# A change to a kernel

A Trainium2 kernel in Tile. Each change is traced through the code before it is run; then its result is given, and at the end why.

## The inputs

From the reference program:

~~~python
D_MODEL = 1024
BATCH = 1
SEQ = 512
DEPTH = 1
MIX_WIDTH = D_MODEL
S5_WIDTH = D_MODEL // 4
S5_GROUP_DIM = 16
S5_GROUPS = S5_WIDTH // S5_GROUP_DIM
S5_STATE = 64
SSD_INNER = MIX_WIDTH - S5_WIDTH
SSD_HEAD_DIM = 64
SSD_HEADS = SSD_INNER // SSD_HEAD_DIM
SSD_GROUPS = 4
SSD_HPG = SSD_HEADS // SSD_GROUPS
SSD_STATE = 128
SSD_CONV = 4
SSD_CHUNK = 128
SSD_CONV_DIM = SSD_INNER + 2 * SSD_GROUPS * SSD_STATE
IN_COLS = S5_WIDTH + SSD_INNER + SSD_CONV_DIM + SSD_HEADS
MEM_LEN = 256
XA_HEADS = 4
XA_HEAD_DIM = D_MODEL // XA_HEADS
D_FF = 256 * ((8 * D_MODEL // 3 + 255) // 256)
FFN_CONV = 3
NORM_EPS = 1e-6
CHUNK = 64
Q_BLOCK = 128
MIX_WIDTH_2 = D_MODEL
HG_WIDTH = MIX_WIDTH_2 // 2
HG_HEADS = 4
HG_DK = HG_WIDTH // HG_HEADS
FOX_WIDTH = MIX_WIDTH_2 - HG_WIDTH
FOX_HEADS = 8
FOX_DH = FOX_WIDTH // FOX_HEADS
IN_COLS_2 = 4 * HG_WIDTH + 3 * FOX_WIDTH + FOX_HEADS
N_EXPERT_GROUPS = 4
EXPERTS_PER_GROUP = 4
N_EXPERTS = N_EXPERT_GROUPS * EXPERTS_PER_GROUP
def setup_inputs(seed=0):
    out = dict(first_inputs(seed))
    for name, value in second_inputs(seed + 1).items():
        if name != "x":
            out[name + "_2"] = value
    return out
def setup_inputs(seed=0):
    import zlib
    import numpy as np
    out = dict(_drawn_inputs(seed))
    spreads = {}
    factors = {'s5_lambda_re': 8.0,
     's5_b_re': 3.371,
     's5_b_im': 2.96,
     's5_c_re': 4.027,
     's5_c_im': 2.936,
     'ssd_d': 3.092,
     'xa_norm_w': 6.327,
     'mem_norm_w': 5.215,
     'ffn_norm_w': 2.782,
     'ffn_conv_b': 4.276,
     'hg_norm_2': 4.115,
     'fox_norm_2': 3.467,
     'ffn_norm_2': 2.912,
     'b_group_2': 2.969,
     'b_expert_2': 6.669,
     'final_norm_2': 2.729}
    for name, (base, spread) in spreads.items():
        noise = np.random.default_rng([zlib.crc32(name.encode()), seed]).standard_normal(out[name].shape)
        drawn = base * np.exp(spread * noise) if base else spread * noise
        out[name] = __import__('jax').numpy.asarray(drawn.astype(out[name].dtype))
    for name, factor in factors.items():
        out[name] = (out[name] * factor).astype(out[name].dtype)
    return out
~~~

## The kernel

This version passes the check below. Parts that the changes do not touch are left out, as marked.

~~~python
import math
from contextlib import ExitStack
import concourse.bass as bass
import concourse.tile as tile
from concourse import mybir
F32 = mybir.dt.float32
F32R = mybir.dt.float32r
BF16 = mybir.dt.bfloat16
I32 = mybir.dt.int32
U32 = mybir.dt.uint32
AF = mybir.ActivationFunctionType
OP = mybir.AluOpType
# ... lines 13 to 15 left out
P = 128
T = 512
NT = 4
D = 1024
KD = 8
EPS = 1e-6
NEG = -1e30
def dap(t, off, dims):
    return bass.AP(tensor=t.tensor, offset=t.offset + off, ap=dims)
class Split:
    def __init__(s, hi, lo):
        s.hi, s.lo = hi, lo
class Back:
    def __init__(s):
        s.q = []
    def add(s, gen):
        s.q.append(gen)
    def adv(s, n):
        for _ in range(n):
            if not s.q:
                return
            try:
                next(s.q[0])
            except StopIteration:
                s.q.pop(0)
    def drain(s):
        while s.q:
            s.adv(1)
class Kern:
    def __init__(s, ctx, tc, A, out, dbg=None):
        s.ctx, s.tc, s.nc, s.A, s.out = ctx, tc, tc.nc, A, out
# ... lines 47 to 51 left out
    def pool(s, name, bufs=1, side=None, space=None, ctx=None):
        kw = {}
        if space is not None:
            kw["space"] = space
        if side is not None:
            kw["side"] = side
        return (ctx or s.ctx).enter_context(s.tc.tile_pool(name=name, bufs=bufs, **kw))
    def consts(s):
# ... lines 60 to 64 left out
        s.ident = c.tile([P, P], F32, name="ident")
        nc.vector.tensor_scalar(s.ident, jp, 0.0, None, op0=OP.is_equal)
# ... lines 67 to 77 left out
        nc.vector.tensor_scalar(s.neg_gt, jp, 0.0, NEG, op0=OP.is_gt, op1=OP.mult)
    def bcast(s, pool, src, off, n, name):
# ... lines 80 to 94 stand in the diff
        n = kk * cols
        hv = hi[:, :n].rearrange("p (k c) -> p k c", k=kk)
        lv = lo[:, :n].rearrange("p (k c) -> p k c", k=kk)
# ... lines 98 to 105 stand in the diff
        mm(ps, a.hi[asl], b.lo[bsl], start=False, stop=False)
        mm(ps, a.lo[asl], b.hi[bsl], start=False, stop=last)
    def rstd(s, ss, n, width, pool):
        nc = s.nc
        v = pool.tile([P, n], F32, name="rs_v")
        nc.vector.tensor_scalar(v, ss, 1.0 / width, EPS, op0=OP.mult, op1=OP.add)
# ... lines 112 to 125 left out
    def put_split(s, ps, hi, lo):
        s.nc.scalar.activation(hi, ps, AF.Copy)
        s.nc.vector.tensor_sub(lo, ps, hi.bitcast(F32))
    def transposes(s, src, k0, nk, dst, tt, dk=None):
        nc = s.nc
        dk = k0 if dk is None else dk
        ps = s.ptr.tile([P, 512], F32, name="tr")
# ... lines 133 to 135 left out
        sl = (slice(None), slice(dk, dk + nk), slice(tt * P, (tt + 1) * P))
        if isinstance(dst, Split):
            s.put_split(pv, dst.hi[sl], dst.lo[sl])
        else:
            nc.vector.tensor_copy(dst[sl], pv)
    def norm_T(s, x, gain, dst, tt):
# ... lines 142 to 144 left out
        for k0 in (0, 4):
            s.transposes(h, k0, 4, dst, tt)
    def new_hT(s, pool, name="hT", n=KD):
# ... lines 148 to 193 stand in the diff
            return pool.tile([P] + shape, F32, name=nm)
        y = t("sp_y")
        nc.scalar.activation(y, ax, AF.Exp, scale=-1.0)
# ... lines 197 to 211 left out
    def s5_params(s, pc, po):
        nc, A = s.nc, s.A
# ... lines 214 to 216 left out
        ld = pc.tile([8, 2], F32, name="s5_ld")
# ... lines 218 to 230 left out
        ps = s.ptr.tile([P, 512], F32, name="tr")
# ... lines 232 to 327 left out
        pg = pc.tile([P, 2, 8, 8], F32, name="s5_pg")
# ... lines 329 to 347 left out
        kk = pc.tile([P, 16, P], F32, name="s5_kk", tag="s5_B8")
# ... lines 349 to 375 left out
        xt = pc.tile([P, 8, 16, 8], F32, name="s5_xt")
# ... lines 377 to 392 left out
                ps = s.ptr.tile([P, 512], F32, name="tr")
# ... lines 394 to 417 left out
        nc, A = s.nc, s.A
        V = nc.vector
        ud = s.s5ud
        U = pu.tile([P, 16, 64], F32, name="s5_U")
# ... lines 422 to 437 left out
        t1 = pu.tile([P, 2, 8, 8], F32, name="s5_t1")
# ... lines 439 to 518 left out
        nc, A = s.nc, s.A
# ... lines 520 to 535 left out
        ps = s.psm.tile([P, 512], F32, name="sm")
# ... lines 537 to 540 left out
        cs = pd.tile([P, 2, 4, 12], F32, name="ssd_cs")
# ... lines 542 to 553 left out
        ps = s.psm.tile([P, 512], F32, name="sm")
        L = pl.tile([P, 3, P], F32, name="ssd_L", bufs=3)
        sl = slice(c * P, (c + 1) * P)
# ... lines 557 to 567 left out
    def ssd_main(s, pl, zs, mixT):
# ... lines 569 to 571 left out
        for c in range(4):
# ... lines 573 to 578 left out
                pt = s.ptr.tile([P, 512], F32, name="tr")
# ... lines 580 to 612 left out
            if c < 3:
                nx = pl.tile([P, 12, 64], F32, name="ssd_S", bufs=2)
                for half in range(2):
                    hs = slice(half * 6, half * 6 + 6)
# ... lines 617 to 638 left out
    def rows_T(s, pool, specs, name):
# ... lines 640 to 642 left out
        for src, off, k in specs:
            nc.gpsimd.dma_start(r[n:n + k, :], dap(src, off, [[P, k], [1, P]]))
            n += k
        ps = s.ptr.tile([P, 512], F32, name="tr")
        nc.tensor.transpose(ps[:, :n], r[:n, :], s.ident[:n, :n])
        cols = pool.tile([P, n], F32, name=name)
        nc.vector.tensor_copy(cols, ps[:, :n])
        return cols
    def mixer1(s):
        nc, A = s.nc, s.A
        V = nc.vector
        LD = 2828
# ... lines 655 to 657 left out
        hT = s.new_hT(s.hA)
        with ExitStack() as xc:
            xp = s.pool("x1", ctx=xc, side="right")
            x = xp.tile([P, NT, D], F32, name="x")
            for tt in range(NT):
                nc.sync.dma_start(x[:, tt], dap(A["x"], tt * P * D, [[D, P], [1, D]]))
            g = s.bcast(s.gain, A["mix_norm_w"], 0, D, "gain")
            s.cols1 = s.rows_T(s.cp, [(A["ssd_conv_w"], 0, 56), (A["ssd_conv_b"], 0, 14), (A["s5_d"], 0, 2),
# ... lines 666 to 672 stand in the diff
        pc = s.pool("s5c", ctx=pc_ctx, side="right")
        s.uT = po.tile([P, 2, 512], F32, name="uT")
        s.s5ud = s.dram.tile([256, 512], F32, name="s5_ud")
        def ev_u(m, ps):
            uP = s.tmp.tile([P, 512], F32, name="uP", tag="h")
            nc.scalar.activation(uP.rearrange("p (b a) -> p a b", b=8),
# ... lines 679 to 686 stand in the diff
                s.mm3(psd[:, tt * 12:tt * 12 + 12], hT, (slice(None), k, slice(tt * P, tt * P + P)),
                      wdt, (slice(None), k), k == 0, k == KD - 1)
        pd = s.pool("ssdd", ctx=ctx)
        for _ in s.ssd_dt(pd, psd[:, :48].rearrange("p (a b) -> p a b", a=4)):
            pass
        bg.add(s.s5_params(pc, po))
# ... lines 693 to 695 left out
        def conv(j, ps, dst):
            y = s.tmp.tile([P, 512], F32, name="cv", tag="h")
            nc.scalar.activation(y, ps, AF.Identity, scale=cw[:, 42 + j:43 + j], bias=cw[:, 56 + j:57 + j])
            for i in (1, 2, 3):
                V.scalar_tensor_tensor(y[:, i:], ps[:, :512 - i], cw[:, (3 - i) * 14 + j:(3 - i) * 14 + j + 1],
                                       y[:, i:], op0=OP.mult, op1=OP.add)
            nc.scalar.activation(dst, y, AF.Silu)
        def ev_bc(j0):
            def f(m, ps):
                j = j0 + m
                conv(j, ps, s.BT[:, j - 6] if j < 10 else s.CT[:, j - 10])
            return f
        def ev_x(j0):
# ... lines 709 to 714 stand in the diff
                nc.scalar.activation(s.xtok[:, :, (j0 + m) * P:(j0 + m + 1) * P],
                                     pt.rearrange("p (c t) -> p c t", c=4), AF.Copy)
            return f
        for j0 in (6, 8, 10, 12, 0, 2, 4):
            if j0 == 0:
                bg.drain()
                pc_ctx.close()
                pu_ctx = ExitStack()
                pu = s.pool("s5u", ctx=pu_ctx, side="right")
                xb2 = s.pool("xbc2", ctx=ctx)
# ... lines 725 to 746 stand in the diff
        po_ctx.close()
        s.kvp = s.pool("kv", ctx=s.kv_ctx, side="right")
        with ExitStack() as c2:
# ... lines 750 to 752 left out
            for _ in s.ssd_main(pl, s.zs, mixT):
# ... lines 754 to 756 left out
        return mixT
    def mem_kv(s, pm):
        nc, A = s.nc, s.A
        g = s.bcast(s.gain, A["mem_norm_w"], 0, D, "gain")
        memT = pm.tile([P, KD, 256], F32, name="memT")
        for tt in range(2):
            x = s.tmp.tile([P, D], F32, name="memx", tag="h")
            nc.sync.dma_start(x, dap(A["mem"], tt * P * D, [[D, P], [1, D]]))
            s.norm_T(x, g, memT, tt)
# ... lines 766 to 772 stand in the diff
                    nc.tensor.matmul(ps[:, :256], w[:, k, m * P:(m + 1) * P], memT[:, k], start=k == 0, stop=k == KD - 1)
                nc.scalar.activation(s.KT[:, 2 * u + m], ps[:, :256], AF.Copy)
# ... lines 775 to 781 stand in the diff
                        nc.tensor.matmul(pss[tt], memT[:, kg, tt * P:tt * P + P], w[:, k], start=kg == 0, stop=kg == 7)
            for tt in range(2):
                nc.scalar.activation(s.Vt[:, tt, half * 512:half * 512 + 512], pss[tt], AF.Copy)
    def xa_head(s, pool, h, q, oT):
        nc = s.nc
        V = nc.vector
        p = pool.tile([P, NT, 256], F32, name="xa_p", bufs=2)
        sm = s.stat.tile([P, NT], F32, name="xa_sum")
        nm = s.stat.tile([P, NT], F32, name="xa_nm")
        sc = 1.0 / 16.0
        for t2 in range(2):
            ps = s.psm.tile([P, 512], F32, name="sm")
            for i in range(2):
                tt = 2 * t2 + i
                for j in range(2):
                    nc.tensor.matmul(ps[:, i * 256:i * 256 + 256], q[:, j, tt * P:tt * P + P], s.KT[:, 2 * h + j],
                                     start=j == 0, stop=j == 1)
            n2 = nm[:, 2 * t2:2 * t2 + 2]
            V.tensor_reduce(n2, ps.rearrange("p (a b) -> p a b", a=2), AX.X, OP.max, negate=True)
            V.tensor_scalar_mul(n2, n2, sc)
            for i in range(2):
                tt = 2 * t2 + i
                nc.scalar.activation(p[:, tt], ps[:, i * 256:i * 256 + 256], AF.Exp, scale=sc, bias=nm[:, tt:tt + 1],
                                     accum_out=sm[:, tt:tt + 1])
            yield
        rs = s.stat.tile([P, NT], F32, name="xa_rs")
        V.reciprocal(rs, sm)
        pT = pool.tile([P, 2, T], F32, name="xa_pT", bufs=2)
        for tt in range(NT):
            V.tensor_scalar_mul(p[:, tt], p[:, tt], rs[:, tt:tt + 1])
        for j in range(2):
            ps = s.ptr.tile([P, 512], F32, name="tr")
            for tt in range(NT):
                nc.tensor.transpose(ps[:, tt * P:tt * P + P], p[:, tt, j * P:(j + 1) * P], s.ident)
            nc.scalar.activation(pT[:, j], ps, AF.Copy)
            yield
        for i in range(2):
            ps = s.psm.tile([P, 512], F32, name="sm")
            for j in range(2):
                nc.tensor.matmul(ps, s.Vt[:, j, h * 256 + i * P:h * 256 + i * P + P], pT[:, j], start=j == 0, stop=j == 1)
            s.put_split(ps, oT.hi[:, 2 * h + i], oT.lo[:, 2 * h + i])
            yield
    def normer(s, gain_src, dst):
        g = s.bcast(s.gain, gain_src, 0, D, "gain")
# ... lines 826 to 843 stand in the diff
        nc, A = s.nc, s.A
        V = nc.vector
        LD, F, NF = 5632, 2816, 22
        c = ExitStack()
        pa = s.pool("act", ctx=c)
# ... lines 849 to 855 stand in the diff
                    nc.scalar.activation(y, ps, AF.Identity, scale=cw[:, 44 + f:45 + f], bias=cw[:, 66 + f:67 + f])
                    for d in (1, 2):
                        w = (2 - d) * NF + f
                        V.scalar_tensor_tensor(y[:, d:], ps[:, :512 - d], cw[:, w:w + 1], y[:, d:],
                                               op0=OP.mult, op1=OP.add)
# ... lines 861 to 867 stand in the diff
            g = k // KD
            if (half, g) not in cur:
                n = min(KD, NF - g * KD)
                a = s.new_hT(s.hA if (half + g) % 2 == 0 else s.hB)
                for i in range(n):
                    s.put_split(act[:, g * KD + i], a.hi[:, i], a.lo[:, i])
                cur[half, g] = a
            return cur[half, g]
        g1 = s.bcast(pa, A["final_norm_w"], 0, D, "gain1")
        g2 = s.bcast(s.gain, A["attn_norm_2"], 0, D, "gain")
        hT = []
        def after(tt):
            if not hT:
                hT.append(s.new_hT(s.hA))
            x = s.x[:, tt]
            r = s.row_rstd(x, D)
# ... lines 884 to 905 stand in the diff
        c2 = s.cols2
# ... lines 907 to 927 left out
            s.hg_mask[l] = m
# ... lines 929 to 937 stand in the diff
        k = pt.tile([P, T], F32, name="hg_k", bufs=2)
        nc.scalar.activation(k, f, AF.Copy, scale=-1.0, bias=1.0)
        b = pt.tile([P, T], F32, name="hg_b", bufs=2)
        V.tensor_tensor_scan(b, s.hg_rst, lf, 0.0, OP.mult, OP.add)
        yield
        ps = s.psm.tile([P, 512], F32, name="sm")
        for tt in range(NT):
            sl = slice(tt * P, tt * P + P)
            nc.tensor.matmul(ps[:, sl], k[:, sl], q[:, sl], start=True, stop=True)
        V.tensor_mul(PT[:, h], ps.rearrange("p (a b) -> p a b", a=NT), s.ident[:, None, :].to_broadcast([P, NT, P]))
        yield
        for l in range(6, -1, -1):
            m = 1 << l
            sh = [P, T // (2 * m), m]
            def halves(t):
# ... lines 953 to 965 left out
            for tt in range(NT):
                sl = slice(tt * P, tt * P + P)
# ... lines 968 to 981 left out
        ps = s.ptr.tile([P, 512], F32, name="tr")
        for tt in range(3):
# ... lines 984 to 986 left out
    def hgrn_out(s, pool, PT, kd, qx, el, v, gs, mixT):
# ... lines 988 to 990 left out
        for tt in range(NT):
            sl = slice(tt * P, tt * P + P)
            ps = s.psm.tile([P, 512], F32, name="sm")
            for h in range(4):
                hs = slice(h * P, h * P + P)
# ... lines 996 to 1025 left out
        nc, A = s.nc, s.A
# ... lines 1027 to 1035 left out
        ps = s.psm.tile([P, 512], F32, name="sm")
        for tt in range(NT):
# ... lines 1038 to 1045 left out
        pt = s.ptr.tile([P, 512], F32, name="tr")
# ... lines 1047 to 1052 left out
    def fox_main(s, pool, qa, ka, v, on):
        nc, A = s.nc, s.A
        V = nc.vector
        fn = s.bcast(pool, A["fox_norm_2"], 0, 64, "fox_fn")
        for tt in range(NT):
            n = (tt + 1) * P
            sl = slice(tt * P, tt * P + P)
            po = s.pmm.tile([P, 512], F32, name="mm")
            sm = s.stat.tile([P, 8], F32, name="fox_sm")
            nm = s.stat.tile([P, 8], F32, name="fox_nm")
            for h in range(8):
# ... lines 1064 to 1070 left out
                pt = s.ptr.tile([P, 512], F32, name="tr")
# ... lines 1072 to 1097 left out
    def mixer2(s, hT):
        nc, A = s.nc, s.A
        V = nc.vector
        LD = 3592
# ... lines 1102 to 1107 left out
        pt = s.pool("hgt", ctx=ct, side="right")
        PT = ph.tile([P, 4, NT, P], F32, name="hg_PT")
# ... lines 1110 to 1116 stand in the diff
                h = h0 + i % 2
                if i < 2:
                    t = pt.tile([P, T], F32, name="hg_f", bufs=2)
                    nc.scalar.activation(t, ps, AF.Sigmoid)
                    fq[h] = [t]
                else:
                    t = pt.tile([P, T], F32, name="hg_q", bufs=2)
# ... lines 1124 to 1148 stand in the diff
                    nc.scalar.activation(dst[0:64, 2 * (m0 + i) + j], ps[j * 64:j * 64 + 64], AF.Copy, scale=sc)
            return f
# ... lines 1151 to 1160 stand in the diff
        p2 = s.pool("m2b", ctx=c)
        on = p2.tile([P, NT, 512], F32, name="fox_on")
        vi = p2.tile([P, NT, 512], F32, name="hg_v")
# ... lines 1164 to 1175 stand in the diff
        bg.drain()
        s.dbg("fox_on", on)
        for tt in range(NT):
            s.transposes(on[:, tt], 0, 4, mixT, tt, dk=4)
        ct.close()
        c.close()
        return mixT
    def route_consts(s, pool):
        nc, A = s.nc, s.A
# ... lines 1185 to 1201 left out
    def route(s, pool, lg):
# ... lines 1203 to 1228 left out
        el = t([NT, 4], "el")
# ... lines 1230 to 1248 left out
        ps = s.psm.tile([P, 512], F32, name="sm")
        for tt in range(NT):
# ... lines 1251 to 1254 left out
        for tt in range(NT):
# ... lines 1256 to 1280 left out
    def slots(s, pool, rk, info):
        nc = s.nc
        V = nc.vector
        ps = s.psm.tile([P, 512], F32, name="sm")
        oh = pool.tile([P, NT, P], F32R, name="sl_oh", bufs=2)
        for tt in range(NT):
            V.tensor_scalar(oh[:, tt], s.slot, rk(tt), None, op0=OP.is_equal)
        for tt in range(NT):
# ... lines 1289 to 1293 left out
        ix = pool.tile([P, 1], I32, name="sl_i", bufs=3)
        V.tensor_scalar(ix, v[:, 1:2], big, None, op0=OP.add)
        return oh, v, ix
    def scatter(s, ys, ix):
        return s.nc.gpsimd.indirect_dma_start(out=s.yd[:, :],
                                              out_offset=bass.IndirectOffsetOnAxis(ap=ix[:, 0:1], axis=0),
                                              in_=ys, in_offset=None, bounds_check=2 * T - 1, oob_is_err=False)
    def pick(s, oh, put):
        for k0 in (0, 4):
            ps = s.ptr.tile([P, 512], F32, name="tr")
            for i in range(4):
                cs = slice((k0 + i) * P, (k0 + i + 1) * P)
                n = 0
                for tt in range(NT):
                    for part in (s.xn.hi, s.xn.lo):
                        s.nc.tensor.matmul(ps[:, i * P:(i + 1) * P], part[:, tt, cs], oh[:, tt],
# ... lines 1310 to 1346 stand in the diff
        rv = nc.values_load(s.cmax[0:1, 0:1], min_val=0, max_val=T)
        for b in range(1, 4):
            with tc_if(s.tc, rv > b * P):
                rb = pool.tile([P, NT, 16], F32, name="mo_rk")
                V.tensor_scalar_sub(rb, s.rk, float(b * P))
                with s.tc.For_i(0, 16, 1) as e:
# ... lines 1353 to 1356 left out
                    oh, v, ix = s.slots(pool, lambda tt: r1[:, tt:tt + 1], lambda tt: i1[:, tt])
                    xT = pool.tile([P, KD, P], F32, name="mo_x", tag="ex_xh", bufs=2)
                    s.pick(oh, lambda k0, ps: V.tensor_copy(xT[:, k0:k0 + 4], ps))
                    pss = []
                    for W in (A["w_gate_2"], A["w_up_2"]):
                        ps = s.pmm.tile([P, 512], F32, name="mm")
# ... lines 1363 to 1365 left out
                            w = s.rawp.tile([P, 4, 512], F32, name="raw")
# ... lines 1367 to 1372 left out
                    hT = pool.tile([P, 4, P], F32, name="mo_hT", tag="ex_hh", bufs=2)
                    ps = s.ptr.tile([P, 512], F32, name="tr")
# ... lines 1375 to 1377 left out
                    ys = pool.tile([P, D], F32, name="mo_y", tag="ex_y", bufs=3)
                    We = A["w_down_2"][0, bass.ds(e, 1)].rearrange("o (k p) c -> p (o k) c", p=P)
                    for half in range(2):
                        w = s.rawp.tile([P, 4, 512], F32, name="raw")
                        nc.sync.dma_start(w, We[:, :, half * 512:half * 512 + 512])
                        ps = s.pmm.tile([P, 512], F32, name="mm")
# ... lines 1384 to 1387 left out
    def moe(s, mixT):
        nc, A = s.nc, s.A
# ... lines 1390 to 1393 left out
        for tt in range(NT):
# ... lines 1395 to 1397 left out
        s.xn = Split(pr.tile([P, NT, D], F32R, name="xn_hi"), pr.tile([P, NT, D], F32R, name="xn_lo"))
# ... lines 1399 to 1405 left out
        def after(tt):
            x = s.x[:, tt]
            r = s.row_rstd(x, D)
            h = s.tmp.tile([P, D], F32, name="h", tag="h")
            V.scalar_tensor_tensor(h, x, r, g, op0=OP.mult, op1=OP.mult)
            hT = tp.tile([P, KD, P], F32, name="rt_h")
            for k0 in (0, 4):
                ps = s.ptr.tile([P, 512], F32, name="tr")
                for i in range(4):
                    nc.tensor.transpose(ps[:, i * P:(i + 1) * P], h[:, (k0 + i) * P:(k0 + i + 1) * P], s.ident)
                nc.scalar.activation(hT[:, k0:k0 + 4], ps.rearrange("p (k t) -> p k t", k=4), AF.Copy)
# ... lines 1417 to 1423 stand in the diff
        s.route(pr, lg)
        s.dbg("info", s.info)
        s.dbg("rk", s.rk)
        ct.close()
        s.hAc.close()
        pe = s.pool("ex", ctx=c)
# ... lines 1430 to 1449 stand in the diff
                y = pe.tile([P, D], F32, name="fin_y", tag="ex_y", bufs=3)
                (nc.sync if j else nc.scalar).dma_start(y, s.yd[j * T + tt * P:j * T + (tt + 1) * P, :])
# ... lines 1452 to 1457 left out
            nc.sync.dma_start(dap(s.out, tt * P * D, [[D, P], [1, D]]), o)
# ... lines 1459 to 1461 left out
def build(tc, A, out, dbg=None, upto=99):
    with ExitStack() as ctx:
        s = Kern(ctx, tc, A, out, dbg)
        s.consts()
# ... lines 1466 to 1472 stand in the diff
        s.gain = s.pool("gain", bufs=1)
        s.dram = s.pool("dram", space=DRAM)
        s.pmm = s.pool("pmm", bufs=4, space=PSUM)
# ... lines 1476 to 1480 left out
        mixT = s.mixer1()
        s.dbg("mixT", mixT.hi.bitcast(F32))
# ... lines 1483 to 1485 left out
        s.xd = s.dram.tile([T, D], F32, name="xd")
        s.x = xp.tile([P, NT, D], F32, name="x")
        for tt in range(NT):
# ... lines 1489 to 1495 stand in the diff
        hT = s.ffn(hT)
        s.dbg("x3", s.x)
        x1c.close()
        tmpc.close()
        mixT = s.mixer2(hT)
        s.dbg("mix2", mixT.hi.bitcast(F32))
        s.moe(mixT)
_INS = ["x", "mem", "mix_norm_w", "w_in", "s5_lambda_re", "s5_lambda_im", "s5_log_dt", "s5_b_re", "s5_b_im",
        "s5_c_re", "s5_c_im", "s5_d", "s5_w_glu", "ssd_conv_w", "ssd_conv_b", "ssd_dt_bias", "ssd_a_log", "ssd_d",
        "ssd_norm_w", "w_out", "xa_norm_w", "mem_norm_w", "xa_wq", "xa_wk", "xa_wv", "xa_wo", "ffn_norm_w",
# ... lines 1506 to 1513 left out
    arrays, A = {}, {}
# ... lines 1515 to 1517 left out
        A[name] = nc.dram_tensor(f"in_{name}", a.shape, mybir.dt.from_np(a.dtype), kind="ExternalInput").ap()
# ... lines 1519 to 1523 left out
~~~

## The check

Each version is built for the chip and then run in the instruction-level simulator with its race detector on. The run must end, and the outputs must be finite and agree with the reference within bounds. A version can fail by a data race, a semaphore race, a deadlock, NaN or inf, wrong values, a read of memory that it has not written, or a refusal by the build. The simulator fills memory that was never written with NaN and refuses most reads of bytes that still belong to an earlier tile. Tile gives a tile its slot at its first write; tiles of one tag take their slots in the order in which the code first writes them, while other ready work may be reordered; a deadlock over slots is found when the kernel is built.

## Change 1, to the kernel above

~~~diff
--- before.py
+++ after.py
@@ -80,15 +80,106 @@
         t = pool.tile([P, n], F32, name=name)
         s.nc.scalar.dma_start(t, dap(src, off, [[0, P], [1, n]]))
         return t
+    def plan_units(s):
+        U = []
+        def cols(n, c, ld, native=False):
+            U.append((n, c, ld, KD, 256, native))
+        def tok(n, c, ld, nk=KD, native=False):
+            for k in range(0, nk, 4):
+                U.append((n, k * P * ld + c, ld, min(4, nk - k), 512, native))
+        for c in [0] + [1024 + j * P for j in (6, 8, 10, 12, 0, 2, 4)]:
+            cols("w_in", c, 2828)
+        tok("w_in", 256, 2828)
+        cols("w_in", 768, 2828)
+        for u in range(4):
+            cols("xa_wk", u * 256, D, True)
+        for h in range(2):
+            tok("xa_wv", h * 512, D, native=True)
+        for h in range(2):
+            tok("w_out", h * 512, D)
+        for u in range(4):
+            cols("xa_wq", u * 256, D)
+        for h in range(2):
+            tok("xa_wo", h * 512, D)
+        for j in range(11):
+            cols("ffn_w_up", j * 256, 5632)
+            cols("ffn_w_up", 2816 + j * 256, 5632)
+        for h in range(2):
+            tok("ffn_w_down", h * 512, D, 22)
+        for h in (0, 2):
+            cols("w_in_2", 512 + h * P, 3592)
+            cols("w_in_2", h * P, 3592)
+        for c in (2048, 2304, 2560, 2816):
+            cols("w_in_2", c, 3592)
+        for c in (3072, 1024, 1536):
+            tok("w_in_2", c, 3592)
+        for h in range(2):
+            tok("w_out_2", h * 512, D)
+        for e in range(17):
+            if e < 16:
+                tok("w_gate_2", e * D * 512, 512)
+                tok("w_up_2", e * D * 512, 512)
+            if e:
+                for h in range(2):
+                    tok("w_down_2", (e - 1) * 512 * D + h * 512, D, 4)
+        s.units = U
+        s.u_take = s.u_load = s.u_split = 0
+        s.raw_live = s.hi_live = 0
+        s.held = []
+        s.got = {}
+        s.todo = []
+        s.bg = Back()
+        s.rate = 0
     def ring(s, kind):
         r = s.rings[kind]
         r.append(r.pop(0))
         return r[-1]
-    def load(s, src, off, ld, kk, cols, tag="raw", pool=None):
-        r = s.ring("raw").tile([P, 2048], F32, name=tag)
-        v = r[:, :kk * cols].rearrange("p (k c) -> p k c", k=kk)
-        s.nc.sync.dma_start(v, dap(src, off, [[ld, P], [P * ld, kk], [1, cols]]))
-        return v
+    def fill(s):
+        nr, nh = len(s.rings["raw"]), len(s.rings["hi"])
+        while True:
+            if s.u_load < len(s.units) and s.raw_live < nr:
+                n, off, ld, kk, cols, native = s.units[s.u_load]
+                r = s.ring("raw").tile([P, 2048], F32, name="raw")
+                v = r[:, :kk * cols].rearrange("p (k c) -> p k c", k=kk)
+                s.nc.sync.dma_start(v, dap(s.A[n], off, [[ld, P], [P * ld, kk], [1, cols]]))
+                s.got[s.u_load] = v
+                s.u_load += 1
+                s.raw_live += 1
+            elif s.u_split < s.u_load and s.units[s.u_split][5]:
+                s.u_split += 1
+            elif s.u_split < s.u_load and s.hi_live < nh:
+                n, off, ld, kk, cols, native = s.units[s.u_split]
+                s.got[s.u_split] = s.split(s.got[s.u_split], kk, cols)
+                s.u_split += 1
+                s.raw_live -= 1
+                s.hi_live += 1
+            else:
+                return
+    def wunit(s, n, off, ld, kk, cols, native=False, keep=0):
+        i = s.u_take
+        assert s.units[i] == (n, off, ld, kk, cols, native), (i, s.units[i], n, off)
+        while len(s.held) > keep:
+            if s.units[s.held.pop(0)][5]:
+                s.raw_live -= 1
+            else:
+                s.hi_live -= 1
+        s.held.append(i)
+        s.u_take += 1
+        s.fill()
+        assert s.u_split > i
+        todo, s.todo = s.todo, []
+        for k, f in todo:
+            if k:
+                s.todo.append((k - 1, f))
+            else:
+                f()
+        s.bg.adv(s.rate)
+        return s.got.pop(i)
+    def later(s, f, k=0):
+        s.todo.append((k, f))
+    def flush(s):
+        while s.todo:
+            s.todo.pop(0)[1]()
     def split(s, v, kk, cols):
         hi = s.ring("hi").tile([P, 2048], F32R, name="whi")
         lo = s.ring("lo").tile([P, 2048], F32R, name="wlo")
@@ -98,8 +189,13 @@
         s.nc.scalar.activation(hv, v, AF.Copy)
         s.nc.vector.tensor_sub(lv, v, hv.bitcast(F32))
         return Split(hv, lv)
-    def wunit(s, src, off, ld, kk, cols):
-        return s.split(s.load(src, off, ld, kk, cols), kk, cols)
+    def small(s, src, off, ld, cols):
+        r = s.wsm.tile([P, KD, 12], F32, name="ws_r")[:, :, :cols]
+        s.nc.gpsimd.dma_start(r, dap(src, off, [[ld, P], [P * ld, KD], [1, cols]]))
+        w = Split(s.wsm.tile([P, KD, 12], F32R, name="ws_h")[:, :, :cols],
+                  s.wsm.tile([P, KD, 12], F32R, name="ws_l")[:, :, :cols])
+        s.put_split(r, w.hi, w.lo)
+        return w
     def mm3(s, ps, a, asl, b, bsl, first, last):
         mm = s.nc.tensor.matmul
         mm(ps, a.hi[asl], b.hi[bsl], start=first, stop=False)
@@ -148,46 +244,53 @@
         hi = pool.tile([P, KD, T], F32R, name=name + "_hi", tag="hT_hi")
         lo = pool.tile([P, KD, T], F32R, name=name + "_lo", tag="hT_lo")
         return Split(hi, lo)
-    def projT(s, src, cols, ld, hT, evac, halves=False, ntok=T):
-        ws, pss = [], []
-        for c in cols:
-            ws.append(s.wunit(src, c, ld, KD, 256))
-            pss += [s.pmm.tile([P, 512], F32, name="mm") for _ in range(2)]
-        spans = ((0, 256), (256, 512)) if halves else ((0, ntok),)
-        for t0, t1 in spans:
-            for i, ps in enumerate(pss):
-                w, m = ws[i // 2], i % 2
+    def projT(s, src, cols, ld, hT, evac, halves=False):
+        def mms(w, pss, t0, t1):
+            for m, ps in enumerate(pss):
                 for k in range(KD):
                     s.mm3(ps[:, t0:t1], w, (slice(None), k, slice(m * P, (m + 1) * P)),
                           hT, (slice(None), k, slice(t0, t1)), k == 0, k == KD - 1)
-        for i, ps in enumerate(pss):
-            evac(i, ps)
+        def two():
+            return [s.pmm.tile([P, 512], F32, name="mm") for _ in range(2)]
+        def ev(u, pss):
+            for m, ps in enumerate(pss):
+                evac(2 * u + m, ps)
+        if halves:
+            ws, pss = [], []
+            for u, c in enumerate(cols):
+                ws.append(s.wunit(src, c, ld, KD, 256, keep=u))
+                pss.append(two())
+            for t0, t1 in ((0, 256), (256, 512)):
+                for w, p in zip(ws, pss):
+                    mms(w, p, t0, t1)
+            for u, p in enumerate(pss):
+                s.later(lambda u=u, p=p: ev(u, p))
+        else:
+            for u, c in enumerate(cols):
+                w = s.wunit(src, c, ld, KD, 256)
+                p = two()
+                mms(w, p, 0, T)
+                s.later(lambda u=u, p=p: ev(u, p))
     def projR(s, src, ld, nk, get, x, after, step=None):
         nc = s.nc
-        us = [(k, min(4, nk - k)) for k in range(0, nk, 4)]
         for half in range(2):
-            pss = [s.pmm.tile([P, 512], F32, name="mm") for _ in range(NT)]
             cs = slice(half * 512, half * 512 + 512)
-            def run(u, w, a, tt):
-                k0, n = u
-                for k in range(n):
-                    s.mm3(pss[tt], a, (slice(None), (k0 + k) % KD, slice(tt * P, tt * P + P)),
-                          w, (slice(None), k), k0 + k == 0, k0 + k == nk - 1)
-            tail = us[-2:] if half else []
-            for u in us[:len(us) - len(tail)]:
-                w = s.wunit(src, u[0] * P * ld + half * 512, ld, u[1], 512)
-                a = get(half, u[0])
+            pss = None
+            for k0 in range(0, nk, 4):
+                n = min(4, nk - k0)
+                w = s.wunit(src, k0 * P * ld + half * 512, ld, n, 512)
+                pss = pss or [s.pmm.tile([P, 512], F32, name="mm") for _ in range(NT)]
+                a = get(half, k0)
                 for tt in range(NT):
-                    run(u, w, a, tt)
+                    for k in range(n):
+                        s.mm3(pss[tt], a, (slice(None), (k0 + k) % KD, slice(tt * P, tt * P + P)),
+                              w, (slice(None), k), k0 + k == 0, k0 + k == nk - 1)
+                    if k0 + n == nk:
+                        nc.vector.tensor_add(x[:, tt, cs], x[:, tt, cs], pss[tt])
+                        if half:
+                            after(tt)
                 if step:
                     step()
-            ta = [(u, s.wunit(src, u[0] * P * ld + half * 512, ld, u[1], 512), get(half, u[0])) for u in tail]
-            for tt in range(NT):
-                for t in ta:
-                    run(*t, tt)
-                nc.vector.tensor_add(x[:, tt, cs], x[:, tt, cs], pss[tt])
-                if half:
-                    after(tt)
     def softplus_neg(s, pool, ax, shape):
         nc = s.nc
         def t(nm):
@@ -666,7 +769,8 @@
                                       (A["s5_lambda_re"], 0, 8), (A["s5_lambda_im"], 0, 8)], "cols1")
             for tt in range(NT):
                 s.norm_T(x[:, tt], g, hT, tt)
-        bg = Back()
+        bg = s.bg
+        s.rate = 8
         po_ctx = ExitStack()
         po = s.pool("s5o", ctx=po_ctx, side="right")
         pc_ctx = ExitStack()
@@ -679,8 +783,8 @@
                                  ps.rearrange("p (a b) -> p a b", b=8), AF.Copy)
             nc.scalar.dma_start(s.s5ud[m * P:(m + 1) * P, :], uP)
             V.tensor_copy(s.uT[:, m], ps)
-        s.projT(A["w_in"], [0], LD, hT, ev_u, halves=True)
-        wdt = s.split(s.load(A["w_in"], 2816, LD, KD, 12), KD, 12)
+        s.projT("w_in", [0], LD, hT, ev_u, halves=True)
+        wdt = s.small(A["w_in"], 2816, LD, 12)
         psd = s.psm.tile([P, 512], F32, name="sm")
         for tt in range(NT):
             for k in range(KD):
@@ -709,6 +813,8 @@
             def f(m, ps):
                 xt = s.tmp.tile([P, 512], F32, name="xt", tag="h")
                 conv(j0 + m, ps, xt)
+                s.later(lambda: tr(m, xt), 0)
+            def tr(m, xt):
                 pt = s.ptr.tile([P, 512], F32, name="tr")
                 for c in range(4):
                     nc.tensor.transpose(pt[:, c * P:(c + 1) * P], xt[:, c * P:(c + 1) * P], s.ident)
@@ -725,22 +831,23 @@
                 s.xtok = xb2.tile([P, 4, 768], F32, name="xtok")
                 s.zs = xb2.tile([P, 4, 768], F32, name="zs")
                 bg.add(s.s5_main(pu, s.dram, None))
-            s.projT(A["w_in"], [1024 + j0 * P], LD, hT, ev_x(j0) if j0 < 6 else ev_bc(j0))
-            bg.adv(8)
-        nxt = 0
+            s.projT("w_in", [1024 + j0 * P], LD, hT, ev_x(j0) if j0 < 6 else ev_bc(j0))
+        s.rate = 12
         for c0, cols, kk in ((0, 512, 4), (512, 256, 8)):
             pss = [s.pmm.tile([P, 512], F32, name="mm") for _ in range(NT)]
             for u in range(8 // kk):
-                w = s.wunit(A["w_in"], u * kk * P * LD + 256 + c0, LD, kk, cols)
+                w = s.wunit("w_in", u * kk * P * LD + 256 + c0, LD, kk, cols)
                 for tt in range(NT):
                     for k in range(kk):
                         kg = u * kk + k
                         s.mm3(pss[tt][:, :cols], hT, (slice(None), kg, slice(tt * P, tt * P + P)),
                               w, (slice(None), k), kg == 0, kg == 7)
-                    bg.adv(3)
-            for tt in range(NT):
-                nc.scalar.activation(s.zs[:, tt, c0:c0 + cols], pss[tt][:, :cols], AF.Silu)
+            def ev_z(c0=c0, cols=cols, pss=pss):
+                for tt in range(NT):
+                    nc.scalar.activation(s.zs[:, tt, c0:c0 + cols], pss[tt][:, :cols], AF.Silu)
+            s.later(ev_z)
         bg.drain()
+        s.flush()
         mixT = s.new_hT(s.hA)
         s.put_split(s.s5y, mixT.hi[:, 0:2], mixT.lo[:, 0:2])
         pu_ctx.close()
@@ -766,7 +873,7 @@
         s.KT = s.kvp.tile([P, KD, 256], F32, name="KT")
         s.Vt = s.kvp.tile([P, 2, D], F32, name="Vt")
         for u in range(4):
-            w = s.load(A["xa_wk"], u * 256, D, KD, 256)
+            w = s.wunit("xa_wk", u * 256, D, KD, 256, True)
             for m in range(2):
                 ps = s.pmm.tile([P, 512], F32, name="mm")
                 for k in range(KD):
@@ -775,7 +882,7 @@
         for half in range(2):
             pss = [s.pmm.tile([P, 512], F32, name="mm") for _ in range(2)]
             for u in range(2):
-                w = s.load(A["xa_wv"], u * 4 * P * D + half * 512, D, 4, 512)
+                w = s.wunit("xa_wv", u * 4 * P * D + half * 512, D, 4, 512, True)
                 for tt in range(2):
                     for k in range(4):
                         kg = u * 4 + k
@@ -826,18 +933,16 @@
         return lambda tt: s.norm_T(s.x[:, tt], g, dst, tt)
     def cross(s, hT):
         nc, A = s.nc, s.A
-        bg = Back()
         with ExitStack() as c:
             pool = s.pool("xa", ctx=c, side="right")
             oT = s.new_hT(s.hA)
             for h in range(4):
                 q = pool.tile([P, 2, T], F32, name="xa_q", bufs=2)
-                s.projT(A["xa_wq"], [h * 256], D, hT, lambda m, ps: nc.scalar.activation(q[:, m], ps, AF.Copy),
+                s.projT("xa_wq", [h * 256], D, hT, lambda m, ps, q=q: nc.scalar.activation(q[:, m], ps, AF.Copy),
                         halves=h == 0)
-                bg.add(s.xa_head(pool, h, q, oT))
-                bg.drain()
+                s.later(lambda h=h, q=q: [None for _ in s.xa_head(pool, h, q, oT)], 1 if h < 3 else 0)
             hF = s.new_hT(s.hB)
-            s.projR(A["xa_wo"], D, KD, lambda half, k: oT, s.x, s.normer(A["ffn_norm_w"], hF))
+            s.projR("xa_wo", D, KD, lambda half, k: oT, s.x, s.normer(A["ffn_norm_w"], hF))
         s.kv_ctx.close()
         return hF
     def ffn(s, hF):
@@ -849,7 +954,7 @@
         act = pa.tile([P, NF, T], F32, name="act")
         cw = s.cols2
         for j in range(11):
-            def ev(i, ps):
+            def ev(i, ps, j=j):
                 f = 2 * j + i % 2
                 if i < 2:
                     y = s.tmp.tile([P, 512], F32, name="cv", tag="h")
@@ -861,7 +966,7 @@
                     nc.scalar.activation(act[:, f], y, AF.Silu)
                 else:
                     V.tensor_mul(act[:, f], act[:, f], ps)
-            s.projT(A["ffn_w_up"], [j * 256, F + j * 256], LD, hF, ev, halves=j == 0)
+            s.projT("ffn_w_up", [j * 256, F + j * 256], LD, hF, ev, halves=j == 0)
         s.dbg("act", act)
         cur = {}
         def get(half, k):
@@ -884,22 +989,23 @@
             V.scalar_tensor_tensor(x, x, r, g1, op0=OP.mult, op1=OP.mult)
             nc.sync.dma_start(s.xd[tt * P:(tt + 1) * P, :], x)
             s.norm_T(x, g2, hT[0], tt)
-        s.projR(A["ffn_w_down"], D, NF, get, s.x, after)
+        s.projR("ffn_w_down", D, NF, get, s.x, after)
         c.close()
         return hT[0]
     def projTok(s, src, col, ld, hT, evac, step=None):
-        pss = [s.pmm.tile([P, 512], F32, name="mm") for _ in range(NT)]
+        pss = None
         for u in range(2):
             w = s.wunit(src, u * 4 * P * ld + col, ld, 4, 512)
+            pss = pss or [s.pmm.tile([P, 512], F32, name="mm") for _ in range(NT)]
             for tt in range(NT):
                 for k in range(4):
                     kg = u * 4 + k
                     s.mm3(pss[tt], hT, (slice(None), kg, slice(tt * P, tt * P + P)), w, (slice(None), k),
                           kg == 0, kg == 7)
+                if u == 1:
+                    s.later(lambda tt=tt: evac(tt, pss[tt]))
                 if step:
                     step()
-        for tt in range(NT):
-            evac(tt, pss[tt])
     def hgrn_consts(s, pool):
         nc = s.nc
         V = nc.vector
@@ -929,9 +1035,10 @@
         s.hg_rst = pool.tile([P, T], F32, name="hg_rst")
         V.memset(s.hg_rst, 1.0)
         V.memset(s.hg_rst.rearrange("p (a b) -> p a b", b=P)[:, :, 0:1], 0.0)
-    def hgrn_head(s, pt, h, f, q, PT, kd, qx, el):
+    def hgrn_head(s, pt, h, fq, PT, kd, qx, el):
         nc = s.nc
         V = nc.vector
+        f, q = fq[h]
         lf = pt.tile([P, T], F32, name="hg_E", bufs=3)
         nc.scalar.activation(f, f, AF.Identity, scale=s.hg_lb[:, 1, h:h + 1], bias=s.hg_lb[:, 0, h:h + 1])
         nc.scalar.activation(lf, f, AF.Ln)
@@ -1110,7 +1217,7 @@
         kd = ph.tile([P, 4, 3, P], F32, name="hg_kd")
         qx = ph.tile([P, 4, T], F32, name="hg_qx")
         el = ph.tile([P, 4, NT], F32, name="hg_el")
-        bg = Back()
+        bg = s.bg
         fq = {}
         def ev_f(h0):
             def f(i, ps):
@@ -1124,25 +1231,23 @@
                     nc.scalar.activation(t, ps, AF.Silu)
                     fq[h].append(t)
             return f
-        W = A["w_in_2"]
+        W = "w_in_2"
         for h0 in (0, 2):
             s.projT(W, [512 + h0 * P, h0 * P], LD, hT, ev_f(h0), halves=h0 == 0)
             for h in (h0, h0 + 1):
-                bg.add(s.hgrn_head(pt, h, *fq[h], PT, kd, qx, el))
-            if h0 == 0:
-                bg.adv(10)
+                bg.add(s.hgrn_head(pt, h, fq, PT, kd, qx, el))
+            s.rate = 6
         qa = pf.tile([66, 8, T], F32, name="fox_q")
         ka = pf.tile([66, 8, T], F32, name="fox_k")
         nc.gpsimd.memset(qa[64:66], 1.0)
         nc.gpsimd.memset(ka[64:66], 1.0)
-        wf = s.split(s.load(W, 3584, LD, KD, 8), KD, 8)
+        wf = s.small(A[W], 3584, LD, 8)
         psf = s.psm.tile([P, 512], F32, name="sm")
         for tt in range(NT):
             for k in range(KD):
                 s.mm3(psf[:, tt * 8:tt * 8 + 8], hT, (slice(None), k, slice(tt * P, tt * P + P)),
                       wf, (slice(None), k), k == 0, k == KD - 1)
         s.fox_cum(pf, qa, ka, psf[:, :32].rearrange("p (a b) -> p a b", a=4))
-        bg.adv(3)
         def ev_qk(dst, sc, m0):
             def f(i, ps):
                 for j in range(2):
@@ -1151,10 +1256,10 @@
         for base, dst, sc in ((2048, qa, 0.125), (2560, ka, 1.0)):
             for u in range(2):
                 s.projT(W, [base + u * 256], LD, hT, ev_qk(dst, sc, 2 * u))
-                bg.adv(5)
         vf = pf.tile([P, NT, 512], F32, name="fox_v")
-        s.projTok(W, 3072, LD, hT, lambda tt, ps: nc.scalar.activation(vf[:, tt], ps, AF.Copy), lambda: bg.adv(2))
+        s.projTok(W, 3072, LD, hT, lambda tt, ps: nc.scalar.activation(vf[:, tt], ps, AF.Copy))
         bg.drain()
+        s.flush()
         ct.close()
         ct = ExitStack()
         pt = s.pool("foxt", ctx=ct, side="right")
@@ -1164,12 +1269,14 @@
         gs = p2.tile([P, NT, 512], F32, name="hg_g")
         hn = s.bcast(pt, A["hg_norm_2"], 0, P, "hg_n")
         bg.add(s.fox_main(pt, qa, ka, vf, on))
-        s.projTok(W, 1024, LD, hT, lambda tt, ps: nc.scalar.activation(vi[:, tt], ps, AF.Copy), lambda: bg.adv(4))
+        s.rate = 16
+        s.projTok(W, 1024, LD, hT, lambda tt, ps: nc.scalar.activation(vi[:, tt], ps, AF.Copy))
         def ev_g(tt, ps):
             nc.scalar.activation(gs[:, tt], ps, AF.Silu)
             g4 = gs[:, tt].rearrange("p (h d) -> p h d", h=4)
             V.tensor_mul(g4, g4, hn[:, None, :].to_broadcast([P, 4, P]))
-        s.projTok(W, 1536, LD, hT, ev_g, lambda: bg.adv(4))
+        s.projTok(W, 1536, LD, hT, ev_g)
+        s.flush()
         mixT = s.new_hT(s.hA)
         for _ in s.hgrn_out(pt, PT, kd, qx, el, vi, gs, mixT):
             bg.adv(2)
@@ -1310,37 +1417,42 @@
                                            start=n == 0, stop=n == 2 * NT - 1)
                         n += 1
             put(k0, ps.rearrange("p (k t) -> p k t", k=4))
-    def expert_up(s, pool, e, oh):
-        nc, A = s.nc, s.A
+    def expert_gate(s, pool, e, xT, which):
+        ps = s.pmm.tile([P, 512], F32, name="mm")
+        for u in range(2):
+            w = s.wunit(which, e * D * 512 + u * 4 * P * 512, 512, 4, 512)
+            for k in range(4):
+                s.mm3(ps, xT, (slice(None), u * 4 + k), w, (slice(None), k), u + k == 0, u * 4 + k == 7)
+        return ps
+    def expert_pick(s, pool, oh):
         xT = Split(pool.tile([P, KD, P], F32R, name="ex_xh", bufs=2), pool.tile([P, KD, P], F32R, name="ex_xl", bufs=2))
         s.pick(oh, lambda k0, ps: s.put_split(ps, xT.hi[:, k0:k0 + 4], xT.lo[:, k0:k0 + 4]))
-        pss = []
-        for W in (A["w_gate_2"], A["w_up_2"]):
-            ps = s.pmm.tile([P, 512], F32, name="mm")
-            pss.append(ps)
-            for u in range(2):
-                w = s.wunit(W, e * D * 512 + u * 4 * P * 512, 512, 4, 512)
-                for k in range(4):
-                    s.mm3(ps, xT, (slice(None), u * 4 + k), w, (slice(None), k), u + k == 0, u * 4 + k == 7)
+        return xT
+    def expert_h(s, pool, pg, pu):
         h = pool.tile([P, 512], F32, name="ex_h", bufs=2)
-        nc.scalar.activation(h, pss[0], AF.Silu)
-        nc.vector.tensor_mul(h, h, pss[1])
+        s.nc.scalar.activation(h, pg, AF.Silu)
+        s.nc.vector.tensor_mul(h, h, pu)
         return h
-    def expert_down(s, pool, e, h, v, ix):
-        nc, A = s.nc, s.A
+    def expert_hT(s, pool, h):
         hT = Split(pool.tile([P, 4, P], F32R, name="ex_hh", bufs=2), pool.tile([P, 4, P], F32R, name="ex_hl", bufs=2))
         ps = s.ptr.tile([P, 512], F32, name="tr")
         for i in range(4):
-            nc.tensor.transpose(ps[:, i * P:(i + 1) * P], h[:, i * P:(i + 1) * P], s.ident)
+            s.nc.tensor.transpose(ps[:, i * P:(i + 1) * P], h[:, i * P:(i + 1) * P], s.ident)
         s.put_split(ps.rearrange("p (k t) -> p k t", k=4), hT.hi, hT.lo)
+        return hT
+    def expert_down(s, pool, e, hT, v, ix):
+        nc = s.nc
         ys = pool.tile([P, D], F32, name="ex_y", bufs=3)
         for half in range(2):
-            w = s.wunit(A["w_down_2"], e * 512 * D + half * 512, D, 4, 512)
+            w = s.wunit("w_down_2", e * 512 * D + half * 512, D, 4, 512)
             ps = s.pmm.tile([P, 512], F32, name="mm")
             for k in range(4):
                 s.mm3(ps, hT, (slice(None), k), w, (slice(None), k), k == 0, k == 3)
-            nc.scalar.activation(ys[:, half * 512:half * 512 + 512], ps, AF.Copy, scale=v[:, 2:3])
-        return s.scatter(ys, ix)
+            def ev(half=half, ps=ps):
+                nc.scalar.activation(ys[:, half * 512:half * 512 + 512], ps, AF.Copy, scale=v[:, 2:3])
+                if half:
+                    s.scatter(ys, ix)
+            s.later(ev)
     def experts_more(s, pool):
         nc, A = s.nc, s.A
         V = nc.vector
@@ -1417,7 +1529,7 @@
             for k in range(KD):
                 nc.tensor.matmul(pl[:, tt * 20:tt * 20 + 20], hT[:, k], s.wr[:, k], start=k == 0, stop=k == KD - 1)
             s.put_split(h, s.xn.hi[:, tt], s.xn.lo[:, tt])
-        s.projR(A["w_out_2"], D, KD, lambda half, k: mixT, s.x, after)
+        s.projR("w_out_2", D, KD, lambda half, k: mixT, s.x, after)
         s.dbg("x4", s.x)
         lg = pr.tile([P, NT, 20], F32, name="rt_lg")
         V.tensor_add(lg, pl[:, :80].rearrange("p (t n) -> p t n", t=NT), s.rb[:, None, :].to_broadcast([P, NT, 20]))
@@ -1430,20 +1542,30 @@
         raw2 = s.pool("raw2", ctx=c, bufs=3)
         hi2 = s.pool("hi2", ctx=c)
         lo2 = s.pool("lo2", ctx=c)
-        s.rings["raw"] = [s.rawp, raw2, s.rawp, raw2, raw2]
-        s.rings["hi"] = [s.hip, hi2, s.hip]
-        s.rings["lo"] = [s.lop, lo2, s.lop]
+        s.rings["raw"] = [raw2, raw2, raw2, s.rawp, s.rawp]
+        s.rings["hi"] = [hi2, s.hip, s.hip]
+        s.rings["lo"] = [lo2, s.lop, s.lop]
         def prep(e):
             return s.slots(pe, lambda tt: s.rk[:, tt, e:e + 1], lambda tt: s.info[:, tt, e])
-        sl = [prep(0), prep(1)]
-        hs = []
+        sl = [prep(0)]
+        xT = s.expert_pick(pe, sl[0][0])
+        h = None
         for e in range(17):
             if e < 16:
-                hs.append(s.expert_up(pe, e, sl[e][0]))
+                pg = s.expert_gate(pe, e, xT, "w_gate_2")
             if e:
-                s.expert_down(pe, e - 1, hs[e - 1], *sl[e - 1][1:])
-            if e + 2 < 16:
-                sl.append(prep(e + 2))
+                hT = s.expert_hT(pe, h)
+            if e < 16:
+                if e + 1 < 16:
+                    sl.append(prep(e + 1))
+                    xn = s.expert_pick(pe, sl[e + 1][0])
+                pu = s.expert_gate(pe, e, xT, "w_up_2")
+                xT = xn
+            if e:
+                s.expert_down(pe, e - 1, hT, *sl[e - 1][1:])
+            if e < 16:
+                h = s.expert_h(pe, pg, pu)
+        s.flush()
         s.experts_more(pe)
         for tt in range(NT):
             for j in range(2):
@@ -1466,7 +1588,9 @@
         s.rawp = s.pool("raw", bufs=2)
         s.hip = s.pool("hi", bufs=2)
         s.lop = s.pool("lo", bufs=2)
-        s.rings = {"raw": [s.rawp], "hi": [s.hip], "lo": [s.lop]}
+        s.rings = {"raw": [s.rawp] * 2, "hi": [s.hip] * 2, "lo": [s.lop] * 2}
+        s.wsm = s.pool("wsm", bufs=1)
+        s.plan_units()
         s.stat = s.pool("stat", bufs=4)
         tmpc = ExitStack()
         s.tmp = s.pool("tmp", bufs=3, side="right", ctx=tmpc)
@@ -1489,7 +1613,7 @@
             s.nc.sync.dma_start(s.x[:, tt], dap(A["x"], tt * P * D, [[D, P], [1, D]]))
         s.cols2 = s.rows_T(s.cp, [(A["ffn_conv_w"], 0, 66), (A["ffn_conv_b"], 0, 22), (A["hg_lb_logits_2"], 0, 8)], "cols2")
         hT = s.new_hT(s.hB)
-        s.projR(A["w_out"], D, KD, lambda half, k: mixT, s.x, s.normer(A["xa_norm_w"], hT))
+        s.projR("w_out", D, KD, lambda half, k: mixT, s.x, s.normer(A["xa_norm_w"], hT))
         s.dbg("x1", s.x)
         hT = s.cross(hT)
         s.dbg("x2", s.x)
~~~

### Trace

**1. Hunks in order.**
- `plan_units`, `fill`, `wunit`, `later`, `flush`: a static list of weight units. Counters `raw_live` and `hi_live` bound the tags "raw", "whi" and "wlo". Evacuations go into `todo`, background work into `s.bg`.
- `small`: new pool `wsm`, three tiles [P,8,12].
- `projT`, `projR`, `projTok`: string source, evacuation deferred (not in `projR`).
- mixer1: `ev_u`, `conv`, `tr`, `ev_z` deferred; `flush` added.
- `mem_kv`: native units. `cross`: heads deferred with k=1. `ffn`: `j=j`.
- `hgrn_head` reads `fq` lazily; mixer2 uses rates 6 and 16.
- Experts: pick moved ahead, scatter deferred, new ring orders. `build`: rings of length 2.

**2. Does each take match the plan?** `cols("w_in", 0…)` is followed by 1024+j·128 for j = 6, 8, 10, 12, 0, 2, 4, the same list as the loop. Next come 256 with kk=4 twice, and 768 with kk=8: `u*kk*P*LD + 256 + c0` gives 256, 4·128·2828+256, then 768, all equal. `ffn_w_up` alternates j·256 and 2816+j·256. `ffn_w_down` gives k=0,4,…,20 with n=4,4,4,4,4,2 on both sides. mixer2 takes 512+h·128, then h·128, then 2048, 2304, 2560, 2816, 3072, 1024, 1536, as planned. Experts: gate e, up e, down e−1. The call to `mem_kv` is left out; its own unit tuples match.

**3. Ring counts, first trips.** Take 0: load 0, load 1 (raw 2), split 0 (raw 1, hi 1), load 2, split 1 (hi 2), load 3, stop. `assert s.u_split > i` holds. Take 1 releases 0, splits 2 and loads 4. The new split writes the slot of unit 0, whose matmuls are already in the code and need nothing from unit 2. With `halves` and two columns, `keep=1` leaves unit a held; hi holds a and b, which is 2 of 2, and the next take pops both.

**4. Native units.** These are indices 11–18. At take 10, raw holds 11 and 12, so `u_split` moves to 13. Takes 12 to 17 each release one raw tile and load one. Take 18: load 19, split 19 (raw 1), load 20, split 20 (hi 2), load 21. Can the loads of 20 and 21 wait for ever on the raw tile of 18? Its matmuls need only 18, `memT` and PSUM, so even a strict slot rotation only delays them. Take 19 drops 18 and loads 22. The count never exceeds 2.

**5. `projT` in PSUM.** `pmm` has 4 banks. The evacuation runs at the next `wunit`, before that unit's matmuls first write their tiles. A four-tile `halves` call is likewise emptied first. z: `pss` is named before `wunit` but first written after it, so the pending evacuations precede it. The closures bind `u=u, p=p`, `q=q`, `j=j` and `c0=c0, cols=cols, pss=pss`. `evac(tt, pss[tt])` reads a list local to one `projTok` call, complete by then.

**6. mixer1 producers.** `ev_u` writes `uT` and `s5ud`. It runs at the take for j0=6, ahead of that take's `bg.adv`, and `s5_main` is added later still. `wdt` comes from `small`: DMA to `ws_r`, then an ACT copy and a DVE subtract over the same [:, :, :12], so no unwritten column is read. For cols=8 the slice is 8 wide everywhere.

`tr` for j0=4 is queued at the first z take and run at the second. `ev_z` for 512 runs in `s.flush()`, before `ssd_main` reads `zs`. Tag "h" has 3 slots: y0, xt0, y1, then xt1 in a freed slot. Two stay live until `tr`, which is the first work of the next take. Is one slot enough for background work in between? A blocked write there does not hold `tr`, since `tr` needs only `xt` and a `ptr` tile. Any use of "h" in `s5_main` is on lines left out.

**7. cross.** At the take for head h+2 the list is [head h, ev h+1, head h+1 with k=1]. Head h reads `q` of h, already evacuated. The two `xa_q` slots hold h and h+1. After h=3 the list is [head 2, ev 3, head 3], all k=0, and the first `xa_wo` take runs it before `a = get(...)`. `oT` is therefore complete before `mm3` reads it, and the pools `xa` and `kv` close afterwards.

**8. ffn and `projR`.** The last `ev` for j=10 runs inside the first `ffn_w_down` take; `get`, which splits `act`, comes after `wunit`. Second half: groups 0, 1, 2 lie in hB, hA, hB. `after` writes a new `hT` in hA during k0=20, when the last reads of group 1 (k0=12) are already emitted. Each `tensor_add` follows the stop matmul of its tile.

**9. mixer2 heads.** Heads 0 and 1 are added after the first `projT`. The next take runs the deferred `ev_f`, filling `fq[0]` and `fq[1]`, and only then `bg.adv(6)`. Heads 2 and 3 are added before their `ev_f`, but the next take runs `todo` first. f3 and q3 need slots that head 1 may still read. Can that lock? Head 1 uses `hg_*` tags, `psm` and `ptr`, none waiting on f3 or on `pmm`, so it can be scheduled past the blocked write. `bg.drain()` and `s.flush()` finish everything before `ct.close()`.

**10. fox against `projTok`.** `fox_main` takes `po` from `pmm`, as do four `pss`. If `po` 0 is unfinished, `pss[3]` waits for it; the rest of that token block needs no further "mm" tile as far as the printed lines show. If `po` 1 is first written during the u=1 take, it waits for `pss[0]`, whose u=1 matmuls and evacuation need only weights already split. Every tile's completion depends on tiles earlier in the tag's order, so no cycle forms. `ev_g` and `hn` are finished by `flush` before `hgrn_out`.

**11. Ring switch in moe.** After the last `w_out_2` take: hi has i and i+1 in `hip`; raw has i+2 and i+3 in `rawp`. The first gate take releases i, loads three into `raw2`, splits i+2 into `hi2`, loads into the `rawp` slot of i+2, splits i+3 into the `hip` slot of i, and loads into the `rawp` slot of i+3. Next, i+4 goes to `hip` (freed by i+1) and i+5 to `hi2` (freed by i+2). The orders `[raw2]*3 + [rawp]*2` and `[hi2, hip, hip]` fit this exactly.

**12. Expert loop.** e=0: gate 0, slots and pick 1, up 0, h 0. e=1: gate 1, transpose of h 0, pick 2, up 1, down 0, h 1. e=15: no new pick, and `xn` still exists. e=16: transpose of h 15 and down 15. `ex_xh` holds e and e+1 in two slots; `ix` has e−1, e, e+1 in three, the scatter of e−2 having run at the gate take. PSUM peaks at pg, pu and one down tile plus a pending one, within four. `ev` closes over per-call `ys`, `v`, `ix`. `s.flush()` issues the last scatter before `experts_more`, whose raw tiles find every unit consumed.

**13. Space and removed names.** `wsm` adds 3·384 = 1152 bytes per partition; the total cannot be formed. `load` is gone and no printed new line calls it; hidden callers, or hidden direct use of `rawp`, cannot be seen.

**14. Weighing.** No printed line gives a failure. The riskiest access is the write of tiles in a tag whose last readers come later in the code (`hg_f`, and `po` against `pss`). It closes because those readers need no later tile of the tag. The residual risk is hidden slot use or space. The forecast is a pass.

Verdict before the run: it passes the check (chance of passing: 82 in 100).

### Result

The version passed the check.

## Why change 1 passed

A near version read memory that it had not written, or went out of bounds:

~~~text
RuntimeError: Attempt to read data for sbuf tensor act_3694 (id: 400) accessed memory that's potentially conflicting with
  - s5_oo_756 (line 429, 
~~~

From that version to this one:

~~~diff
--- before.py
+++ after.py
@@ -955,5 +955,5 @@
         cw = s.cols2
         for j in range(11):
-            def ev(i, ps):
+            def ev(i, ps, j=j):
                 f = 2 * j + i % 2
                 if i < 2:
~~~

The gate/up pair of `ffn` is the place that could most easily have broken. `projT` now queues `s.later(lambda u=u, p=p: ev(u, p))`, and the queued evacuation runs inside a later `wunit`. The up half (i = 2, 3) of pass j therefore runs at the first take of pass j+1. `def ev(i, ps, j=j):` freezes j at definition, so `f = 2 * j + i % 2` still names the pair that the gate half wrote.

The near version differs only in `def ev(i, ps):`, so j is looked up when the callback runs. Pass 0 uses `halves`. Both its evacuations run at j = 1 and fill `act[:, 2]` and `act[:, 3]`, leaving 0 and 1 unwritten. The up half of pass 1 runs at j = 2. `V.tensor_mul(act[:, f], act[:, f], ps)` then reads `act[:, 4]` before the gate half of pass 2 has written it. Unwritten bytes of `act` still belong to earlier tiles, which fits the message: a read of `act_3694` against `s5_oo_756`. The message does not name the reading instruction. The read of `act[:, 0]` in `get` is likely; this multiply would read unwritten bytes too.

The rule comes from the code (Python's late binding) and from the checker's refusal of bytes that belong to an earlier tile.

On a chip. No chip run of this version is shown, and a pass in the simulator leaves that open.

The trace in hindsight. The forecast was right. Step 5 decided it, listing `j=j` among the bound names without tracing what an unbound j would do; step 14 ranked other accesses as riskiest.

Three false details:
- Step 4, "At take 10, raw holds 11 and 12, so `u_split` moves to 13": take 9 splits 10, loads 12 and already moves `u_split` to 13.
- Step 6, "which is the first work of the next take": `s.fill()` runs before the queued callbacks.
- Step 9, "Heads 2 and 3 are added before their `ev_f`": this holds only for the q half. That `projT` call does not use `halves`, so its second take has already evacuated f2 and f3 when the heads are added.

Steps 6, 9, 10 and 13 rested partly on left-out lines: use of tag "h" in the background work, the bodies of `hgrn_head` and `fox_main`, hidden callers and total space. The pass settles these for the simulator and the build only.

To carry over. When a change defers a callback defined in a loop past the end of that pass, check each free variable it reads, and work out by hand which tile slice it touches when it actually runs.
